# A change to a kernel

A Trainium2 kernel in Tile. Each change is traced through the code before it is run; then its result is given, and at the end why.

## The inputs

From the reference program:

~~~python
D_MODEL = 1024
BATCH = 1
SEQ = 1024
DEPTH = 2
DEC_BATCH = 1
DEC_SEQ = 1024
PAST_LEN = 128
N_EVEN = (DEPTH + 1) // 2
N_ODD = DEPTH // 2
EPS = 1e-5
D_SSD = D_MODEL
SSD_HEAD_DIM = 64
SSD_HEADS = D_SSD // SSD_HEAD_DIM
SSD_GROUPS = 2
SSD_STATE = 64
SSD_CHUNK = 128
D_CONV = 5
CONV_CH = D_SSD + 2 * SSD_GROUPS * SSD_STATE
D_ATT = D_MODEL
DA_HEAD_DIM = 64
DA_HEADS = D_ATT // (2 * DA_HEAD_DIM)
Q_BLOCK = 128
N_BUCKETS = 32
MAX_DISTANCE = 128
IN_AB = D_SSD + CONV_CH + 2 * SSD_HEADS + 4 * D_ATT
D_AB = D_SSD + D_ATT
D_S5 = D_MODEL
S5_GROUP = 16
S5_GROUPS = D_S5 // S5_GROUP
S5_STATE = 64
IN_C = 2 * D_S5
kernel_name = 'hybrid_ssd_diffattn_s5_encoder'
_first_inputs = setup_inputs
_narrow_inputs = setup_inputs
~~~

The reference program's inputs, by name, type and shape:

~~~text
x_prompt: float32 [1, 1024, 1024]
x_sample: float32 [1, 1024, 1024]
norm_w: float32 [2, 1024]
final_norm_w: float32 [1024]
rel_bias: float32 [32, 8]
w_in_ab: float32 [1, 1024, 6432]
conv_w: float32 [1, 5, 1280]
conv_b: float32 [1, 1280]
ssd_dt_bias: float32 [1, 2, 16]
ssd_A_log: float32 [1, 2, 16]
ssd_D: float32 [1, 16]
ssd_norm_w: float32 [1, 1024]
diff_lambda: float32 [1, 4, 64]
diff_subln_w: float32 [1, 128]
w_out_ab: float32 [1, 2048, 1024]
w_in_c: float32 [1, 1024, 2048]
s5_lambda_re: float32 [1, 2, 64, 64]
s5_lambda_im: float32 [1, 2, 64, 64]
s5_log_dt: float32 [1, 2, 64]
s5_B_re: float32 [1, 64, 64, 16]
s5_B_im: float32 [1, 64, 64, 16]
s5_C_re: float32 [1, 2, 64, 16, 64]
s5_C_im: float32 [1, 2, 64, 16, 64]
s5_D: float32 [1, 1024]
w_glu: float32 [1, 1024, 1024]
b_glu: float32 [1, 1024]
w_out_c: float32 [1, 1024, 1024]
~~~

## The kernel

This version passes the check below. Parts that the changes do not touch are left out, as marked.

~~~python
import math
from contextlib import ExitStack, contextmanager
import numpy as np
import concourse.bass as bass
import concourse.bacc as bacc
import concourse.tile as tile
from concourse import mybir
from concourse.bass_utils import run_bass_kernel_spmd
from concourse.masks import make_identity
F32 = mybir.dt.float32
F32R = mybir.dt.float32r
BF16 = mybir.dt.bfloat16
I32 = mybir.dt.int32
AF = mybir.ActivationFunctionType
AL = mybir.AluOpType
AX = mybir.AxisListType
PSUM = bass.MemoryType.PSUM
# ... lines 18 to 23 left out
EPS = 1e-5
VPRIO = 1000000
EVD, EVS, EVG = 5, 6, 8
SLATE = 400
EB, ACOMB = 4, 2
HFAST = True
# ... lines 30 to 36 stand in the diff
def bucket_onehot():
    rel = np.arange(-1023, 1024)
    n = np.abs(rel)
    b = np.where(n < 8, n, 7 + sum((n >= e).astype(np.int64) for e in BUCKET_EDGES))
    b = b + np.where(rel > 0, 16, 0)
    oh = np.zeros((32, TOPL), np.float32)
    oh[b, np.arange(2047)] = 1.0
    return oh
class Kern:
# ... lines 46 to 57 left out
    def nm(self, p):
        self.n += 1
        return f"{p}_{self.n}"
    def dt_(self, shape, name, dt=F32):
        return self.dram.tile(shape, dt, tag=name, name=name)
    def ct(self, shape, name, dt=F32):
        return self.const.tile(shape, dt, tag=name, name=name)
    def psq(self):
        return self.ps.tile([128, 512], F32, tag="q", name=self.nm("q"), bufs=3)
    def psv(self):
        return self.ps.tile([128, 512], F32, tag="pv", name=self.nm("pv"), bufs=1)
    def pst(self):
        return self.ps.tile([128, 512], F32, tag="tr", name=self.nm("tr"), bufs=2)
# ... lines 71 to 85 left out
    def dma(self, out, in_):
        self.nc.sync.dma_start(out=out, in_=in_)
    def mm(self, out, l, r, start, stop):
        self.nc.tensor.matmul(out, lhsT=l, rhs=r, start=start, stop=stop)
    def tt(self, out, a, b, op, eng=None):
        (eng or self.nc.vector).tensor_tensor(out=out, in0=a, in1=b, op=op)
# ... lines 92 to 98 left out
    def act(self, out, in_, func=AF.Copy, **kw):
        self.nc.scalar.activation(out=out, in_=in_, func=func, **kw)
    def tp(self, out, in_, n=128):
        self.nc.tensor.transpose(out, in_, self.ident[:n, :n])
    C4 = dict(ab=2, E=3, G=2, x=2, y=4)
    def c4(self, sp, tag, shape=(128, 1024)):
# ... lines 105 to 110 left out
    def rsqrt(self, pool, src, n, mul, add, extra=None, tag="rs", fast=False):
# ... lines 112 to 117 left out
        if extra is None:
            self.ts(x, src, mul, AL.mult, add, AL.add)
        else:
            self.stt(x, src, mul, extra, AL.mult, AL.add)
        self.ts(i_, x.bitcast(I32), 1, AL.logical_shift_right)
        self.ts(y.bitcast(I32), i_, -1, AL.mult, 0x5F3759DF, AL.add)
        if not fast:
            g = nc.gpsimd
            for _ in range(3):
# ... lines 127 to 132 left out
        for _ in range(3):
# ... lines 134 to 140 left out
    def setup(self):
        nc, i = self.nc, self.i
        self.ones = self.ct([128, 128], "ones")
        nc.gpsimd.memset(self.ones, 1.0)
        def mask(name, cm, pat, base):
            t = self.ct([128, 128], name)
# ... lines 147 to 153 left out
        self.cw = self.ct([128, 10, 5], "cw")
        with nc.allow_non_contiguous_dma(reason="small"):
            for t in range(5):
                self.dma(self.cw[:, :, t], i["conv_w"][0, t].rearrange("(b p) -> p b", p=128))
            self.nw = self.ct([128, 2, 8], "nw")
            for l in range(2):
                self.dma(self.nw[:, l, :], i["norm_w"][l].rearrange("(b p) -> p b", p=128))
            self.snw = self.ct([128, 8], "snw")
            self.dma(self.snw, i["ssd_norm_w"][0].rearrange("(b p) -> p b", p=128))
            self.cb = self.ct([128, 10], "cb")
# ... lines 164 to 166 left out
        self.subw = self.ct([128, 128], "subw")
        self.dma(self.subw, i["diff_subln_w"][0:1, :].to_broadcast([128, 128]))
        self.ts(self.subw, self.subw, 0.5 * (1.0 - (0.8 - 0.6 * math.exp(0.0))), AL.mult)
        self.dtb = self.ct([128, 32], "dtb")
        self.dma(self.dtb, i["ssd_dt_bias"].rearrange("o d h -> o (d h)").to_broadcast([128, 32]))
        self.An = self.ct([128, 32], "An")
        self.dma(self.An, i["ssd_A_log"].rearrange("o d h -> o (d h)").to_broadcast([128, 32]))
        self.act(self.An, self.An, AF.Exp)
        self.ts(self.An, self.An, -1.0, AL.mult)
        self.Dk = self.ct([128, 16], "Dk")
        self.dma(self.Dk, i["ssd_D"].to_broadcast([128, 16]))
        with self.tc.tile_pool(name="lam", bufs=1) as p:
            lq = p.tile([128, 4, 64], F32, tag="lq", name="lq")
            self.dma(lq, i["diff_lambda"].rearrange("o a b -> o (a b)").to_broadcast([128, 256]))
            pr = p.tile([128, 2, 64], F32, tag="pr", name="lpr")
            self.tt(pr, lq[:, 0::2, :], lq[:, 1::2, :], AL.mult)
            sm = p.tile([128, 2], F32, tag="sm", name="lsm")
            nc.vector.reduce_sum(out=sm, in_=pr, axis=AX.X)
            self.act(sm, sm, AF.Exp)
            self.nlam = self.ct([128, 1], "nlam")
            li = 0.8 - 0.6 * math.exp(0.0)
            self.stt(self.nlam, sm[:, 1:2], -li, sm[:, 0:1], AL.add, AL.subtract)
    def setup_bias(self, pool):
# ... lines 190 to 195 left out
        for c in range(4):
            p = self.pst()
            self.mm(p[0:8, :], rb, oh[:, c * 512:(c + 1) * 512], True, True)
# ... lines 199 to 202 left out
        for h in range(8):
            t = self.dt_([128, TOPL], f"tsk{h}")
            self.dma(t, bd[h:h + 1, :].to_broadcast([128, TOPL]))
# ... lines 206 to 209 left out
    def load_w(self, w, c0, k0=0):
        hi, lo = [], []
        for k in range(8):
# ... lines 213 to 217 left out
            self.tt(l, raw, h.bitcast(F32), AL.subtract, self.nc.gpsimd)
            hi.append(h)
            lo.append(l)
        return hi, lo
    def slots(self):
        return [[None, None], [None, None]]
    def slot(self):
        return tuple(self.ap_.tile([128, 4, 512], F32R, tag="act", name=self.nm("ac"), bufs=8)
                     for _ in range(2))
    def load_half(self, sl, th, hf):
        for kq in range(2):
            a = self.slot()
            for n, part in enumerate(a):
# ... lines 231 to 237 left out
    def store_T(self, th, t, kq, hl):
        c = slice((t % 4) * 128, (t % 4) * 128 + 128)
        for n in range(2):
            self.dma(th[n, t // 4][4 * kq:4 * kq + 4, :, c].rearrange("k p t -> p k t"), hl[n].bitcast(F32))
    def store_split(self, src, th, t, kq, scale=1.0, wcol=None):
        hl = [self.ev(F32R).rearrange("p (k t) -> p k t", t=128) for _ in range(2)]
        self.tr_split2(src, hl[0], hl[1], slice(0, 128), scale, wcol, self.psv)
        self.store_T(th, t, kq, hl)
    def mm_fm(self, out, sl, w, cb, hf):
        hi, lo = w
        c = slice(cb * 128, cb * 128 + 128)
        for k in range(8):
            ah, al = sl[k // 4][hf]
            wh, wl = hi[k][:, c], lo[k][:, c]
            self.mm(out, wh, ah[:, k % 4, :], k == 0, False)
            self.mm(out, wh, al[:, k % 4, :], False, False)
            self.mm(out, wl, ah[:, k % 4, :], False, k == 7)
    def mm_tm(self, out, sl, w, t):
        hi, lo = w
# ... lines 257 to 268 left out
    def split(self, p, hi, lo, scale=1.0):
# ... lines 270 to 280 left out
    def tr_split2(self, src, hi, lo, cols, scale=1.0, wcol=None, ps=None):
# ... lines 282 to 336 left out
        pool, bufs = self.cur["ev"]
# ... lines 338 to 342 left out
    def scratch(self, s):
# ... lines 344 to 365 left out
        x1 = self.dt_([1024, 1024], f"x1{s}")
# ... lines 367 to 407 left out
                oT = x["B"] = sp.tile([128, 8, 128], F32, tag="Bt", name=self.nm("Bt"), bufs=1) if b == 8 else x["B"]
# ... lines 409 to 419 left out
    def proj_qk(self, s, sl, d):
        w = self.i["w_in_ab"][0]
        for which, c0 in (("q", Q0), ("k", K0)):
            for blk in range(2):
                ww = self.load_w(w, c0 + blk * 512)
                for cb in range(4):
                    h = blk * 4 + cb
                    for hf in range(2):
                        p = self.psd()
                        self.mm_fm(p, sl, ww, cb, hf)
                        hi, lo = self.ev(F32R), self.ev(F32R)
# ... lines 431 to 436 left out
    def proj_tm(self, s, sl, d, which, c0, nxt=None):
        w = self.i["w_in_ab"][0]
        for nb in range(2):
            ww = self.load_w(w, c0 + nb * 512)
            for t in range(8):
                p = self.psd()
                self.mm_tm(p, sl, ww, t)
                if which == "v":
                    hi, lo = self.ev(F32R), self.ev(F32R)
# ... lines 446 to 460 left out
    def ssd_dt(self, x, d, sp):
        nc = self.nc
        SH = (128, 2, 8, 16)
        def t(n, shape=SH):
            return sp.tile(list(shape), F32, tag="dt_" + n, name=self.nm(n), bufs=1)
# ... lines 466 to 472 left out
        for dr in range(2):
# ... lines 474 to 479 left out
        self.act(ef, ef, AF.Exp, scale=-1.0)
# ... lines 481 to 491 left out
        for dr in range(2):
# ... lines 493 to 505 left out
        for dr in range(2):
            self.tp(p[:, dr * 128:dr * 128 + 128], acs[:, dr].rearrange("p c h -> p (c h)"))
        self.act(aT[:, 0:256], p[:, 0:256])
        for dr in range(2):
# ... lines 510 to 514 left out
        pv = p.rearrange("p (d c h) -> p d c h", d=2, h=16)
        for dr in range(2):
# ... lines 517 to 532 left out
    def ssd(self, s, x, d, sp):
# ... lines 534 to 536 left out
        for c in range(7, 0, -1):
            xc = self.load_x(d, c, sp)
            p = self.ssd_state(x, xc, c, 1, sp)
            pv = p.rearrange("p (h e) -> p h e", e=64)
# ... lines 541 to 551 left out
        for c in range(8):
            xc = self.load_x(d, c, sp)
            ct = slice(c * 128, c * 128 + 128)
            M = []
            for g in range(2):
                hs = slice(8 * g, 8 * g + 8)
                gr = slice(64 * g, 64 * g + 64)
                AB = []
# ... lines 560 to 564 left out
                E = AB[1]
# ... lines 566 to 575 left out
                G = []
                for dr in range(2):
                    gt = self.c4(sp, "G", (128, 8, 128))
                    self.tt(gt, P[:, dr, :].unsqueeze(1).to_broadcast([128, 8, 128]),
                            B4(x["dt"][:, dr, c, hs], 128), AL.mult, nc.gpsimd)
                    G.append(gt)
                self.tt(G[0], G[0], G[1], AL.add, nc.gpsimd)
                self.tt(E, E, G[0], AL.mult)
                M.append(E)
# ... lines 585 to 592 left out
            for dr, Hs in ((0, Hf), (1, Hbc)):
# ... lines 594 to 596 left out
                for g in range(2):
                    gr = slice(64 * g, 64 * g + 64)
                    hs = slice(8 * g, 8 * g + 8)
                    yo = self.psq()
                    self.mm(yo, x["CT"][gr, ct], Hs[gr], True, True)
# ... lines 602 to 608 left out
            for g in range(2):
                yd = self.psq()
                for h in range(8):
                    self.mm(yd[:, h * 64:h * 64 + 64], M[g][:, h, :], xc[:, 8 * g + h, :], True, True)
                hs = slice(8 * g, 8 * g + 8)
                self.tt(y[:, hs], y[:, hs], yd.rearrange("p (h e) -> p h e", e=64), AL.add)
            if c < 7:
                p = self.ssd_state(x, xc, c, 0, sp)
                pv = p.rearrange("p (h e) -> p h e", e=64)
                Hn = sp.tile([128, 8, 64], F32, tag="Hf", name=self.nm("Hf"), bufs=2)
                if c == 0:
                    nc.vector.tensor_copy(out=Hn, in_=pv)
                else:
                    self.tt(Hn, Hf, B4(x["cd"][:, 0, c], 64), AL.mult)
                    self.tt(Hn, Hn, pv, AL.add)
# ... lines 624 to 632 left out
    def ssd_out(self, ys, c, yf, zt, sp):
# ... lines 634 to 637 left out
        for kq in range(2):
            hl = [sp.tile([128, 4, 128], F32R, tag="yhl", name=self.nm("yhl"), bufs=2) for _ in range(2)]
            pt = self.pst().rearrange("p (k t) -> p k t", t=128)
            for k in range(4):
                self.tp(pt[:, k, :], yf[:, (kq * 4 + k) * 128:(kq * 4 + k) * 128 + 128])
            for k in range(4):
                wc = self.snw[:, kq * 4 + k:kq * 4 + k + 1]
                self.act(hl[0][:, k, :], pt[:, k, :], AF.Copy, scale=wc)
                self.stt(hl[1][:, k, :], pt[:, k, :], wc, hl[0][:, k, :].bitcast(F32), AL.mult, AL.subtract)
            self.store_T(ys, c, kq, hl)
        yield
    def head(self, s, h, d, hp):
        nc = self.nc
        nb, hc = h // 4, slice((h % 4) * 128, (h % 4) * 128 + 128)
# ... lines 652 to 665 left out
        for half in range(2):
# ... lines 667 to 673 left out
            for blk in range(2):
                b = half * 2 + blk
                qc = slice(b * 256, b * 256 + 256)
# ... lines 677 to 689 left out
                for t2 in range(2):
                    t = b * 2 + t2
                    cq = slice(t2 * 128, t2 * 128 + 128)
                    E = []
                    st = hp.tile([128, 8], F32, tag="st", name=self.nm("st"), bufs=4)
                    for m in (1, 0):
                        e = hp.tile([128, 1024], F32, tag="e", name=self.nm("e"), bufs=EB)
                        x0 = 896 - 128 * t - w0
                        for kh in range(2):
                            sp = self.psq()
                            kc = slice(kh * 512, kh * 512 + 512)
                            self.mm(sp, Q[m][:, cq], Kt[m][:, kc], True, False)
                            self.mm(sp, Ql[:, m, cq], Kt[m][0:64, kc], False, True)
                            nc.vector.tensor_tensor_reduce(
                                out=e[:, kc], in0=sp, in1=Tb[:, x0 + kh * 512:x0 + kh * 512 + 512], op0=AL.add,
                                op1=AL.min, scale=1.0, scalar=3.0e38 if kh == 0 else st[:, m:m + 1],
                                accum_out=st[:, m:m + 1] if kh == 0 else st[:, 2 + m:3 + m])
                        self.act(e, e, AF.Exp, scale=-1.0, bias=st[:, 2 + m:3 + m],
                                 accum_out=s0[:, t:t + 1] if m == 0 else st[:, 4:5])
                        E.append(e)
                    e1, e0 = E
                    nc.vector.reciprocal(out=st[:, 5:6], in_=st[:, 4:5])
                    self.stt(st[:, 4:5], s0[:, t:t + 1], self.nlam, st[:, 5:6], AL.mult, AL.mult)
                    if t % 2 < ACOMB:
                        self.act(e1, e1, AF.Copy, scale=st[:, 4:5])
                        self.tt(e0, e0, e1, AL.add, nc.gpsimd)
                    else:
                        self.stt(e0, e1, st[:, 4:5], e0, AL.mult, AL.add)
                    for q in range(2):
                        self.tr_split(e0, q, wT["h", q], wT["l", q], cq)
                    if blk == 0 and t2 == 0:
                        self.flush()
                    yield 5.0
                pv = self.psv()
                for kt in range(8):
# ... lines 725 to 727 left out
                    self.mm(pv[:, 0:256], vh, wh, kt == 0, False)
                    self.mm(pv[:, 0:256], vh, wl, False, False)
                    self.mm(pv[:, 0:256], vl, wh, False, kt == 7)
                oT = hp.tile([128, 256], F32, tag="oT", name=self.nm("oT"), bufs=1)
                self.act(oT, pv[:, 0:256])
                po = self.psv()
                for t2 in range(2):
                    self.tp(po[:, t2 * 128:t2 * 128 + 128], oT[:, t2 * 128:t2 * 128 + 128])
                for t2 in range(2):
                    self.sumsq(po[:, t2 * 128:t2 * 128 + 128], ssq[:, blk * 2 + t2:blk * 2 + t2 + 1])
# ... lines 738 to 742 left out
    def head_out(self, ya, h, half, oall, ssq, s0, gt, hp):
# ... lines 744 to 747 left out
        self.tt(oall, oall, r.unsqueeze(2).to_broadcast([128, 4, 128]), AL.mult)
        self.tt(oall, oall, gt, AL.mult)
        yield
        py = self.psv()
# ... lines 752 to 760 left out
    def out0(self, s, d, part, x, sl1=None):
        sl = self.load_slots(d[("ys", "ya")[part]])
        if part == 1:
            ss = self.io.tile([128, 2, 8], F32, tag="oss", name=self.nm("oss"), bufs=2)
            r = [None, None]
            nxt = self.norm_rows(sl1, lambda t: d["x1", t], self.nw[:, 1, :],
                                 lambda t: r[t // 4][:, t % 4:t % 4 + 1], self.psv if s == 1 else None)
        for nb in range(2):
            c = slice(nb * 512, nb * 512 + 512)
            ww = self.load_w(self.i["w_out_ab"][0], nb * 512, part * 1024)
            for t in range(8):
# ... lines 772 to 780 left out
                self.dma(d["x1", t][:, c], o)
                self.sumsq(o, ss[:, nb, t:t + 1])
                if nb == 1:
                    if t % 4 == 3:
                        h = slice(t - 3, t + 1)
                        self.tt(ss[:, 0, h], ss[:, 0, h], ss[:, 1, h], AL.add)
                        r[t // 4] = self.rsqrt(self.io, ss[:, 0, h], 4, 1.0 / D, EPS, tag="or", fast=True)
                    if t >= 5:
                        nxt.pop(0)()
        if part == 1:
            self.queue += nxt
    def s5_setup(self, p):
# ... lines 793 to 824 stand in the diff
        self.tt(th, li, st, AL.mult)
        MG = 12582912.0
        self.ts(n, th, 1.0 / (2 * math.pi), AL.mult, MG, AL.add)
        self.ts(n, n, -MG, AL.add)
        c1 = 6.28125
        c2 = float(np.float32(int((2 * math.pi - c1) * 2 ** 21) / 2.0 ** 21))
# ... lines 831 to 835 left out
        q2, sn, cs = v(), v(), v()
# ... lines 837 to 841 left out
        poly(sn, [-1 / 39916800.0, 1 / 362880.0, -1 / 5040.0, 1 / 120.0, -1 / 6.0])
        self.stt(sn, sn, 1.0, r, AL.add, AL.mult)
        poly(cs, [-1 / 3628800.0, 1 / 40320.0, -1 / 720.0, 1 / 24.0, -0.5])
        self.ts(cs, cs, 1.0, AL.add)
        for _ in range(2):
            t2 = v()
            self.tt(t2, sn, cs, AL.mult)
# ... lines 849 to 874 stand in the diff
            self.tt(cs, sn, sn, AL.mult)
            self.ts(c8 if k_ == 2 else cs, cs, -2.0, AL.mult, 1.0, AL.add)
            self.ts(s8 if k_ == 2 else sn, t2, 2.0, AL.mult)
        den, nr, cr, ci = v(), v(), v(), v()
        self.tt(den, lr, lr, AL.mult)
        self.tt(t1, li, li, AL.mult)
        self.tt(den, den, t1, AL.add)
        nc.vector.reciprocal(out=den, in_=den)
        self.ts(nr, ar, -1.0, AL.add)
        self.tt(t1, nr, lr, AL.mult)
        self.tt(t2, ai, li, AL.mult)
        self.tt(cr, t1, t2, AL.add)
        self.tt(cr, cr, den, AL.mult)
        self.tt(t1, ai, lr, AL.mult)
        self.tt(t2, nr, li, AL.mult)
        self.tt(ci, t1, t2, AL.subtract)
# ... lines 891 to 930 stand in the diff
        nc.gpsimd.memset(Dc, 0.0)
        for j in range(4):
            nc.vector.tensor_copy(out=eye[32 * j:32 * j + 16, :], in_=self.ident[0:16, 0:16])
        with nc.allow_non_contiguous_dma(reason="small"):
            for j in range(4):
                for a in range(2):
                    g0 = 32 * a + 16 * (j % 2) + j // 2
                    src = bass.AP(tensor=i["s5_D"].tensor, offset=i["s5_D"].offset + g0 * 16, ap=[[1, 16], [32, 8]])
                    self.dma(Dc[32 * j:32 * j + 16, 8 * a:8 * a + 8], src)
        Kd = self.dt_([64, 16, 240], "Kseq")
        self.MIN = [self.dt_([128, 2, 4, 128], f"MIN{k_}") for k_ in range(16)]
# ... lines 942 to 978 stand in the diff
                for x in range(4):
                    self.tp(pp[:, x * 128:x * 128 + 128],
                            G[x // 2, x % 2][:, k_].rearrange("p t c -> p (t c)"))
                if pg % 2 == 0:
                    ms = t("ms", (128, 2, 512), bufs=2)
                self.act(ms[:, pg % 2], pp)
# ... lines 985 to 1005 stand in the diff
                    KA = t("KA", (128, 8, 240), bufs=2)
                KS = KA[:, qi % 8]
                self.act(KS[:, 0:128], pk_[:, 128:256])
                self.act(KS[:, 128:240], pk_[:, 16:128])
                m = KS[:, 112:128]
                self.tt(m, pk_[:, 0:16], m, AL.add)
                self.stt(m, eye, Dc[:, qi:qi + 1], m, AL.mult, AL.add)
                if qi % 8 == 7:
                    kv = Kd.rearrange("(a g q j) c x -> a j g c q x", a=2, g=2, q=8)
                    for j in range(4):
                        self.dma(kv[qi // 8, j // 2, j % 2], KA[32 * j:32 * j + 16])
        self.T = [self.dt_([16, 128, 2, 128], f"T{a}") for a in range(2)]
        for a in range(2):
            for gp in range(2):
                for tt in range(8):
                    g0 = 32 * a + 16 * gp
                    self.dma(self.T[a][:, tt * 16:tt * 16 + 16, gp, :],
                             Kd[g0:g0 + 16, :, (7 - tt) * 16:(7 - tt) * 16 + 128])
    def proj_1(self, s, d, sl):
        for blk in range(4):
            ww = self.load_w(self.i["w_in_c"][0], blk * 512)
            for t in range(8):
# ... lines 1028 to 1030 left out
                rows = slice(t * 128, t * 128 + 128)
# ... lines 1032 to 1034 left out
                    else:
                        self.silu2(p, o)
                if blk < 2:
                    self.dma(d["u", blk][rows], o)
                else:
                    self.dma(d["zc", blk - 2][rows], o)
# ... lines 1041 to 1070 stand in the diff
        for t in range(8):
            if t % 2 == 0:
                r2 = self.ev()
            r = r2[:, t % 2 * 256:t % 2 * 256 + 256]
            self.dma(r.rearrange("p (g f) -> p g f", g=2), rows[t][:, :, q * 128:q * 128 + 128])
            self.act(u[:, :, t, :], r.rearrange("p (g c) -> p g c", c=16))
        return u.rearrange("p g t c -> p g (t c)")
    def s5_turn(self, U, xs):
        for x in xs:
            p = self.pst()
            for k in range(4):
                self.tp(p[:, k * 128:k * 128 + 128], U[:, 4 * x + k, :])
            self.act(U[:, 4 * x:4 * x + 4, :].rearrange("p g x -> p (g x)"), p)
    def s5_pair(self, pg, k, U, sp):
        nc = self.nc
        mi = sp.tile([128, 4, 128], F32, tag="mi", name=self.nm("mi"), bufs=MB)
        self.dma(mi, self.MIN[pg // 2][:, pg % 2])
# ... lines 1088 to 1124 stand in the diff
        for k in range(8):
            gi = q * 8 + k
            pg = a * 16 + gi
            X = self.s5_pair(pg, k, U, sp)
            if k % 4 == 0:
                ps = [self.psq(), self.psq()]
            mo = sp.tile([128, 4, 128], F32, tag="mo", name=self.nm("mo"), bufs=MB)
            self.dma(mo, self.MOUT[pg // 4][:, pg % 4])
# ... lines 1133 to 1145 stand in the diff
                    self.act(w, ps[gp], AF.Square, scale=math.sqrt(0.044715))
                    self.stt(w, w, 1.0, ps[gp], AL.add, AL.mult)
                    self.act(w, w, AF.Tanh, scale=math.sqrt(2.0 / math.pi))
                    self.stt(hq[gp][:, :, (k - 3) * 16:(k + 1) * 16], w.rearrange("p (t f) -> p t f", t=8), 1.0,
                             ps[gp].rearrange("p (t f) -> p t f", t=8), AL.add, AL.mult)
            for f in between.pop(k, ()):
                f()
        hrow = d["h"][a].rearrange("(c t) f -> c t f", t=8)
        for gp in range(2):
            f0 = gp * 256 + q * 128
            self.dma(hrow[:, :, f0:f0 + 128], hq[gp])
        def late(gp, hf):
            kf = a * 4 + gp * 2 + q
            p = self.pst()
            for t4 in range(4):
                self.tp(p[:, t4 * 128:t4 * 128 + 128], hq[gp][:, hf * 4 + t4, :])
            hl = [self.ev(F32R), self.ev(F32R)]
            self.split(p, hl[0], hl[1], 0.5)
            for n in range(2):
# ... lines 1165 to 1174 stand in the diff
        for un in range(4):
            nxt = []
            between = {1 + i: [f] for i, f in enumerate(late)}
            if un < 3:
                between.setdefault(INK, []).append(lambda: nxt.append(self.s5_in((un + 1) // 2, (un + 1) % 2, d, sp)))
                for x in range(4):
                    between.setdefault(4 + x, []).append(lambda x=x: self.s5_turn(nxt[0], [x]))
            late = self.s5_unit(un // 2, un % 2, U, d, sp, between)
            if nxt:
                U = nxt[0]
        for f in late:
            f()
    def glu(self, s, d, big=None):
# ... lines 1188 to 1191 left out
        if big:
            sy = [[tuple(big.tile([128, 4, 512], F32R, tag="yc", name=self.nm("yc"), bufs=8) for _ in range(2))
                   for _ in range(2)] for _ in range(2)]
        late = []
        def store(y, t, nb):
            if big:
                c = slice((t % 4) * 128, (t % 4) * 128 + 128)
# ... lines 1199 to 1201 left out
        for nb in range(2):
            bg = ld()
            self.dma(bg, self.i["b_glu"][0:1, nb * 512:nb * 512 + 512].to_broadcast([128, 512]))
# ... lines 1205 to 1223 left out
    def keep(self):
        a = [self.ap_.tile([128, 4, 512], F32, tag="act", name=self.nm("kp"), bufs=8) for _ in range(5)]
        r = [t[:, j, :] for t in a for j in range(4)]
        return r[0:8], r[8:16], r[16:18]
    def out1(self, s, d, out, sl=None, keep=None):
        sl = sl or self.load_slots(d["yc"])
        rows = d["x1"].rearrange("(c t) f -> t c f", t=8)
# ... lines 1231 to 1233 left out
        for nb in range(2):
            c = slice(nb * 512, nb * 512 + 512)
            ww = self.load_w(self.i["w_out_c"][0], nb * 512)
            if nb == 1:
                for x in range(2):
                    fw.append(keep[2][x] if keep else self.ev())
                    self.dma(fw[x], self.i["final_norm_w"][x * 512:x * 512 + 512].unsqueeze(0)
                             .to_broadcast([128, 512]))
            for t in range(8):
# ... lines 1243 to 1251 left out
                else:
# ... lines 1253 to 1255 left out
                    x0 = keep[0][t] if keep else self.ev()
                    if not keep:
                        self.dma(x0, d["x2", 0][t])
                    for x, xx in ((0, x0), (1, x2)):
# ... lines 1260 to 1262 left out
    def result(g):
        while True:
# ... lines 1265 to 1269 left out
    def drain(g):
        for _ in g:
            pass
    def run(self):
# ... lines 1274 to 1290 left out
        def V(name, f, bufs=0):
# ... lines 1292 to 1317 left out
        rx = self.ct([128, 8], "rx")
# ... lines 1319 to 1328 left out
        sl0, sl1, h0, h1 = (self.slots() for _ in range(4))
        self.ident = self.ct([128, 128], "ident")
# ... lines 1331 to 1365 left out
def build(nc, names_shapes, out_shapes):
    ins = {n: nc.dram_tensor(f"in_{n}_dram", sh, F32, kind="ExternalInput").ap() for n, sh in names_shapes}
    outs = [nc.dram_tensor(f"out_{i}_dram", sh, F32, kind="ExternalOutput").ap()
            for i, sh in enumerate(out_shapes)]
# ... lines 1370 to 1382 left out
~~~

## The check

Each version is built for the chip and then run in the instruction-level simulator with its race detector on. The run must end, and the outputs must be finite and agree with the reference within bounds. A version can fail by a data race, a semaphore race, a deadlock, NaN or inf, wrong values, a read of memory that it has not written, or a refusal by the build. The simulator fills memory that was never written with NaN and refuses most reads of bytes that still belong to an earlier tile. Tile gives a tile its slot at its first write; tiles of one tag take their slots in the order in which the code first writes them, while other ready work may be reordered; a deadlock over slots is found when the kernel is built. The race detector takes semaphore waits and drains, with what follows from them, as order. Queue order serves between TensorE's matmuls and transposes, except in the row-tile case below; on another engine it does not order a compute instruction's write after an earlier compute instruction's read, whatever the distance. It also counts as data races, when nothing orders them, two engines on one PSUM bank and 32-partition quadrant, reads included; two matmuls from different row tiles of one tiling mode into one bank and quadrant; and two Pool instructions in which different Q7 cores both read or both write the same 16 partitions, the cores being counted from each operand's start partition. A wait on an engine's compute instruction covers its earlier compute instructions. Most reads of SBUF or PSUM bytes last written under another tensor's name are refused, padding included.

## Change 1, to the kernel above

~~~diff
--- before.py
+++ after.py
@@ -30,7 +30,8 @@
 WB, WR = 18, 4
 TOPL = 2048
 TENG = (0, 1)
-SENG = (0, 1, 1, 0, 0)
+MENG = (0, 1)
+SENG = (0, 0, 1, 1, 0, 0)
 MB, TB, BB, HB, XB, INK = 2, 3, 3, 3, 3, 1
 Z0, X0, DT0, Q0, K0, V0, G0 = 0, 1024, 2304, 2336, 3360, 4384, 5408
 BUCKET_EDGES = (8, 12, 16, 23, 32, 46, 64, 91)
@@ -793,32 +794,25 @@
         nc, i = self.nc, self.i
         def t(n, shape, dt=F32, bufs=1):
             return p.tile(list(shape), dt, tag="m_" + n, name=self.nm(n), bufs=bufs)
-        def by_pair(src_ps, dst):
-            for gp in range(2):
-                for dr in range(2):
-                    nc.vector.tensor_copy(
-                        out=dst[64 * gp:64 * gp + 64, dr, :].rearrange("p (a b) -> p a b", a=2),
-                        in_=src_ps[:, dr * 64:dr * 64 + 64].rearrange("p (a g b) -> p a g b", a=2, g=2)[:, :, gp, :])
         lam = {}
         for n in ("re", "im"):
             raw = t("lraw", (128, 64))
             self.dma(raw, i["s5_lambda_" + n][0].rearrange("d g p -> (d g) p"))
             pp = self.pst()
             self.tp(pp[0:64, 0:128], raw)
-            lam[n] = t("lam" + n, (128, 2, 32))
-            by_pair(pp[0:64, :], lam[n])
+            lam[n] = t("lam" + n, (128, 64))
+            for dr in range(2):
+                nc.vector.tensor_copy(out=lam[n][64 * dr:64 * dr + 64, :], in_=pp[0:64, dr * 64:dr * 64 + 64])
         lr, li = lam["re"], lam["im"]
-        ldt = t("ldt", (128, 128))
-        self.dma(ldt, i["s5_log_dt"].rearrange("o d g -> o (d g)").to_broadcast([128, 128]))
-        st = t("st", (128, 2, 32))
-        for gp in range(2):
-            r = slice(64 * gp, 64 * gp + 64)
-            self.act(st[r].rearrange("p d (a b) -> p d a b", a=2),
-                     ldt[r].rearrange("p (d a g b) -> p d a g b", d=2, a=2, g=2)[:, :, :, gp, :], AF.Exp)
+        ldt = t("ldt", (128, 64))
+        for dr in range(2):
+            self.dma(ldt[64 * dr:64 * dr + 64], i["s5_log_dt"][:, dr, :].to_broadcast([64, 64]))
+        st = t("st", (128, 64))
+        self.act(st, ldt, AF.Exp)
         k = [0]
         def v():
             k[0] += 1
-            return t(f"v{k[0]}", (128, 2, 32))
+            return t(f"v{k[0]}", (128, 64))
         mag, th, r, n = v(), v(), v(), v()
         self.tt(mag, lr, st, AL.mult)
         self.act(mag, mag, AF.Exp)
@@ -849,26 +843,35 @@
             self.tt(cs, sn, sn, AL.mult)
             self.ts(cs, cs, -2.0, AL.mult, 1.0, AL.add)
             self.ts(sn, t2, 2.0, AL.mult)
-        pw = [t("pwr", (128, 2, 32, 9)), t("pwi", (128, 2, 32, 9))]
-        nc.gpsimd.memset(pw[0][:, :, :, 0], 1.0)
-        nc.gpsimd.memset(pw[1][:, :, :, 0], 0.0)
-        ar, ai = pw[0][:, :, :, 1], pw[1][:, :, :, 1]
+        pw = [t("KA", (128, 8, 240), bufs=2).rearrange("p a b -> p (a b)")[:, 0:576].rearrange("p (g e) -> p g e", e=9)
+              for _ in range(2)]
+        nc.gpsimd.memset(pw[0][:, :, 0], 1.0)
+        nc.gpsimd.memset(pw[1][:, :, 0], 0.0)
+        ar, ai = pw[0][:, :, 1], pw[1][:, :, 1]
         self.tt(ar, mag, cs, AL.mult)
         self.tt(ai, mag, sn, AL.mult)
         t1, t2 = v(), v()
         for e in range(2, 9):
-            br, bi = pw[0][:, :, :, e - 1], pw[1][:, :, :, e - 1]
+            br, bi = pw[0][:, :, e - 1], pw[1][:, :, e - 1]
             self.tt(t1, br, ar, AL.mult)
             self.tt(t2, bi, ai, AL.mult)
-            self.tt(pw[0][:, :, :, e], t1, t2, AL.subtract)
+            self.tt(pw[0][:, :, e], t1, t2, AL.subtract)
             self.tt(t1, br, ai, AL.mult)
             self.tt(t2, bi, ar, AL.mult)
-            self.tt(pw[1][:, :, :, e], t1, t2, AL.add)
-        self.r8 = self.ct([128, 2, 32], "r8")
+            self.tt(pw[1][:, :, e], t1, t2, AL.add)
+        pwi = [t("pgr", (128, 64, 8)), t("pgi", (128, 64, 8))]
+        pwo = [t("phr", (128, 64, 9)), t("phi", (128, 64, 9))]
+        f, b = slice(0, 64), slice(64, 128)
+        for x in range(2):
+            self.act(pwi[x][f], pw[x][f, :, 7::-1])
+            self.act(pwi[x][b], pw[x][b, :, 0:8])
+            self.act(pwo[x][f], pw[x][f])
+            self.act(pwo[x][b], pw[x][b, :, ::-1])
+        self.r8 = self.ct([128, 64], "r8")
         self.tt(self.r8, mag, mag, AL.mult)
         for _ in range(2):
             self.tt(self.r8, self.r8, self.r8, AL.mult)
-        self.w8 = [self.ct([128, 2, 32], f"w8{x}") for x in range(2)]
+        self.w8 = [self.ct([128, 64], f"w8{x}") for x in range(2)]
         c8, s8 = self.w8
         for k_ in range(3):
             self.tt(t2, sn, cs, AL.mult)
@@ -891,40 +894,30 @@
         self.tt(ci, ci, den, AL.mult)
         Bt = {}
         for n in ("re", "im"):
-            Bt[n] = t("B" + n, (128, 32, 16))
-            src = i["s5_B_" + n][0].rearrange("(a g b) p c -> a g p b c", a=2, g=2)
+            Bt[n] = t("ms", (128, 2, 512), bufs=2).rearrange("p a b -> p (a b)").rearrange("p (g c) -> p g c", c=16)
             with nc.allow_non_contiguous_dma(reason="small"):
-                for a in range(2):
-                    for g in range(2):
-                        self.dma(Bt[n][64 * g:64 * g + 64, 16 * a:16 * a + 16, :], src[a, g])
+                for dr in range(2):
+                    self.dma(Bt[n][64 * dr:64 * dr + 64], i["s5_B_" + n][0].rearrange("g p c -> p g c"))
         Ct = {}
         for n in ("re", "im"):
-            Ct[n] = t("C" + n, (128, 2, 32, 16))
+            Ct[n] = t("C" + n, (128, 64, 16))
             for dr in range(2):
                 raw = t("craw", (128, 8, 64), bufs=2)
                 self.dma(raw, i["s5_C_" + n][0, dr].rearrange("(o g) c p -> (g c) o p", g=8))
                 for o in range(8):
                     pp = self.pst()
                     self.tp(pp[0:64, 0:128], raw[:, o])
-                    a, gp, b8 = o // 4, (o // 2) % 2, o % 2
-                    p0 = 16 * a + 8 * b8
-                    nc.vector.tensor_copy(out=Ct[n][64 * gp:64 * gp + 64, dr, p0:p0 + 8, :],
+                    nc.vector.tensor_copy(out=Ct[n][64 * dr:64 * dr + 64, 8 * o:8 * o + 8, :],
                                           in_=pp[0:64, 0:128].rearrange("p (g c) -> p g c", c=16))
-        bb = [t("bbr", (128, 2, 33, 16)), t("bbi", (128, 2, 33, 16))]
-        for x in range(2):
-            nc.gpsimd.memset(bb[x][:, :, 32, :], 0.0)
-        tb = t("tb", (128, 32, 16))
-        for dr in range(2):
-            crb = cr[:, dr, :].unsqueeze(2).to_broadcast([128, 32, 16])
-            cib = ci[:, dr, :].unsqueeze(2).to_broadcast([128, 32, 16])
-            o = bb[0][:, dr, 0:32, :]
-            self.tt(o, Bt["re"], crb, AL.mult)
-            self.tt(tb, Bt["im"], cib, AL.mult)
-            self.tt(o, o, tb, AL.subtract)
-            o = bb[1][:, dr, 0:32, :]
-            self.tt(o, Bt["im"], crb, AL.mult)
-            self.tt(tb, Bt["re"], cib, AL.mult)
-            self.tt(o, o, tb, AL.add)
+        bb = [t("bbr", (128, 65, 16)), t("bbi", (128, 65, 16))]
+        tb = t("tb", (128, 64, 16))
+        crb, cib = (x.unsqueeze(2).to_broadcast([128, 64, 16]) for x in (cr, ci))
+        for x, (p0, p1, op) in enumerate((("re", "im", AL.subtract), ("im", "re", AL.add))):
+            nc.gpsimd.memset(bb[x][:, 64, :], 0.0)
+            o = bb[x][:, 0:64, :]
+            self.tt(o, Bt[p0], crb, AL.mult)
+            self.tt(tb, Bt[p1], cib, AL.mult)
+            self.tt(o, o, tb, op)
         eye = t("eye", (128, 16))
         nc.gpsimd.memset(eye, 0.0)
         Dc = t("Dc", (128, 16))
@@ -942,37 +935,33 @@
         self.MOUT = [self.dt_([128, 4, 4, 128], f"MOUT{k_}") for k_ in range(8)]
         NP = 4
         for q in range(32 // NP):
-            pr = slice(q * NP, q * NP + NP)
+            g0 = 32 * (q // 4) + NP * (q % 4)
             G, Hm = {}, {}
-            for dr in range(2):
-                def pwk(x, lo, n, rev):
-                    ap = pw[x][:, dr, pr, lo:lo + n]
-                    if rev:
-                        ap = ap[:, :, ::-1]
-                    return ap.unsqueeze(3).to_broadcast([128, NP, n, 16])
-                eng = nc.vector
+            for gp in range(2):
+                pr = slice(g0 + 16 * gp, g0 + 16 * gp + NP)
+                eng = nc.gpsimd if MENG[gp] else nc.vector
                 for ri in range(2):
-                    G[dr, ri] = t(f"G{dr}{ri}", (128, NP, 8, 16))
-                    Hm[dr, ri] = t(f"H{dr}{ri}", (128, NP, 9, 16))
-                tg = t(f"tg{dr}", (128, NP, 9, 16))
-                bbv = [bb[x][:, dr, pr, :].unsqueeze(2).to_broadcast([128, NP, 8, 16]) for x in range(2)]
-                pk = [pwk(x, 0, 8, dr == 0) for x in range(2)]
+                    G[gp, ri] = t(f"G{gp}{ri}", (128, NP, 8, 16))
+                    Hm[gp, ri] = t(f"H{gp}{ri}", (128, NP, 9, 16))
+                tg = t(f"tg{gp}", (128, NP, 9, 16))
+                bbv = [bb[x][:, pr, :].unsqueeze(2).to_broadcast([128, NP, 8, 16]) for x in range(2)]
+                pk = [pwi[x][:, pr, :].unsqueeze(3).to_broadcast([128, NP, 8, 16]) for x in range(2)]
                 g_ = tg[:, :, 0:8, :]
-                self.tt(G[dr, 0], bbv[0], pk[0], AL.mult, eng)
+                self.tt(G[gp, 0], bbv[0], pk[0], AL.mult, eng)
                 self.tt(g_, bbv[1], pk[1], AL.mult, eng)
-                self.tt(G[dr, 0], G[dr, 0], g_, AL.subtract, eng)
-                self.tt(G[dr, 1], bbv[0], pk[1], AL.mult, eng)
+                self.tt(G[gp, 0], G[gp, 0], g_, AL.subtract, eng)
+                self.tt(G[gp, 1], bbv[0], pk[1], AL.mult, eng)
                 self.tt(g_, bbv[1], pk[0], AL.mult, eng)
-                self.tt(G[dr, 1], G[dr, 1], g_, AL.add, eng)
-                cv = [Ct[n][:, dr, pr, :].unsqueeze(2).to_broadcast([128, NP, 9, 16]) for n in ("re", "im")]
-                pk = [pwk(x, 0, 9, dr == 1) for x in range(2)]
-                self.tt(Hm[dr, 0], cv[0], pk[0], AL.mult, eng)
+                self.tt(G[gp, 1], G[gp, 1], g_, AL.add, eng)
+                cv = [Ct[n][:, pr, :].unsqueeze(2).to_broadcast([128, NP, 9, 16]) for n in ("re", "im")]
+                pk = [pwo[x][:, pr, :].unsqueeze(3).to_broadcast([128, NP, 9, 16]) for x in range(2)]
+                self.tt(Hm[gp, 0], cv[0], pk[0], AL.mult, eng)
                 self.tt(tg, cv[1], pk[1], AL.mult, eng)
-                self.tt(Hm[dr, 0], Hm[dr, 0], tg, AL.subtract, eng)
-                self.tt(Hm[dr, 1], cv[0], pk[1], AL.mult, eng)
+                self.tt(Hm[gp, 0], Hm[gp, 0], tg, AL.subtract, eng)
+                self.tt(Hm[gp, 1], cv[0], pk[1], AL.mult, eng)
                 self.tt(tg, cv[1], pk[0], AL.mult, eng)
-                self.tt(Hm[dr, 1], Hm[dr, 1], tg, AL.add, eng)
-                self.nc.scalar.mul(out=Hm[dr, 1], in_=Hm[dr, 1], mul=-1.0)
+                self.tt(Hm[gp, 1], Hm[gp, 1], tg, AL.add, eng)
+                self.nc.scalar.mul(out=Hm[gp, 1], in_=Hm[gp, 1], mul=-1.0)
             for k_ in range(NP):
                 pg = q * NP + k_
                 pp = self.pst()
@@ -985,21 +974,22 @@
                 if pg % 2 == 1:
                     self.dma(self.MIN[pg // 2].rearrange("p g a b -> p (g a b)"), ms.rearrange("p g a -> p (g a)"))
             for x in range(4):
-                dr, ri = x // 2, x % 2
-                hv = Hm[dr, ri][:, :, 1:9, :] if dr == 0 else Hm[dr, ri][:, :, 0:8, :]
-                self.dma(self.MOUT[q][:, :, x, :], hv.rearrange("p k a b -> p k (a b)"))
+                for dr in range(2):
+                    r = slice(64 * dr, 64 * dr + 64)
+                    self.dma(self.MOUT[q][r, :, x, :],
+                             Hm[x // 2, x % 2][r, :, 1 - dr:9 - dr, :].rearrange("p k a b -> p k (a b)"))
             yield 8.0
             for qq in range(NP // 2):
                 pk_ = self.pst()
-                for j in range(4):
-                    k_, gp = 2 * qq + j // 2, j % 2
-                    rr = slice(64 * gp, 64 * gp + 64)
-                    for dr in range(2):
+                for dr in range(2):
+                    rr = slice(64 * dr, 64 * dr + 64)
+                    for j in range(4):
+                        k_, gp = 2 * qq + j // 2, j % 2
+                        g = g0 + 16 * gp + k_
                         for ri in range(2):
-                            hv = Hm[dr, ri][rr, k_, 0:8, :] if dr == 0 else Hm[dr, ri][rr, k_, 1:9, :]
-                            lv = bb[ri][rr, dr, q * NP + k_:q * NP + k_ + 2, :]
                             self.mm(pk_[32 * j:32 * j + 32, dr * 128:dr * 128 + 128],
-                                    lv.rearrange("p a b -> p (a b)"), hv.rearrange("p a b -> p (a b)"),
+                                    bb[ri][rr, g:g + 2, :].rearrange("p a b -> p (a b)"),
+                                    Hm[gp, ri][rr, k_, dr:8 + dr, :].rearrange("p a b -> p (a b)"),
                                     ri == 0, ri == 1)
                 qi = q * (NP // 2) + qq
                 if qi % 8 == 0:
@@ -1041,30 +1031,28 @@
                 self.tick()
     def s5_turns(self, p):
         self.TAB = self.dt_([128, 32, 2, 2, 128], "TAB")
-        for dr in range(2):
-            for a in range(4):
-                pr = slice(8 * a, 8 * a + 8)
-                eng = TENG[dr] and self.nc.gpsimd or self.nc.vector
-                tab = p.tile([128, 2, 8, 128], F32, tag=f"tab{dr}", name=self.nm("tab"), bufs=2)
-                tmp = p.tile([128, 2, 8, 64], F32, tag=f"tmp{dr}", name=self.nm("tmp"), bufs=1)
-                T = tab if dr == 0 else tab[:, :, :, ::-1]
-                for x in range(2):
-                    self.act(T[:, x, :, 0], self.w8[x][:, dr, pr])
-                n = 1
-                while n < 128:
-                    wr, wi = (T[:, x, :, n - 1].unsqueeze(2).to_broadcast([128, 8, n]) for x in range(2))
-                    br, bi = T[:, 0, :, 0:n], T[:, 1, :, 0:n]
-                    u, v = tmp[:, 0, :, 0:n], tmp[:, 1, :, 0:n]
-                    orr, oi = T[:, 0, :, n:2 * n], T[:, 1, :, n:2 * n]
-                    self.tt(u, bi, wi, AL.mult, eng)
-                    self.tt(orr, br, wr, AL.mult, eng)
-                    self.tt(orr, orr, u, AL.subtract, eng)
-                    self.tt(v, bi, wr, AL.mult, eng)
-                    self.tt(oi, br, wi, AL.mult, eng)
-                    self.tt(oi, oi, v, AL.add, eng)
-                    n *= 2
-                for x in range(2):
-                    self.dma(self.TAB[:, pr, x, dr, :], tab[:, x])
+        for g8 in range(8):
+            eng = self.nc.gpsimd if TENG[g8 % 2] else self.nc.vector
+            T = p.tile([128, 2, 8, 128], F32, tag=f"tab{g8 % 2}", name=self.nm("tab"), bufs=2)
+            tmp = p.tile([128, 2, 8, 64], F32, tag=f"tmp{g8 % 2}", name=self.nm("tmp"), bufs=1)
+            for x in range(2):
+                self.act(T[:, x, :, 0], self.w8[x][:, 8 * g8:8 * g8 + 8])
+            n = 1
+            while n < 128:
+                wr, wi = (T[:, x, :, n - 1].unsqueeze(2).to_broadcast([128, 8, n]) for x in range(2))
+                br, bi = T[:, 0, :, 0:n], T[:, 1, :, 0:n]
+                u, v = tmp[:, 0, :, 0:n], tmp[:, 1, :, 0:n]
+                orr, oi = T[:, 0, :, n:2 * n], T[:, 1, :, n:2 * n]
+                self.tt(u, bi, wi, AL.mult, eng)
+                self.tt(orr, br, wr, AL.mult, eng)
+                self.tt(orr, orr, u, AL.subtract, eng)
+                self.tt(v, bi, wr, AL.mult, eng)
+                self.tt(oi, br, wi, AL.mult, eng)
+                self.tt(oi, oi, v, AL.add, eng)
+                n *= 2
+            p0 = 16 * (g8 // 4) + 8 * (g8 % 2)
+            for x in range(2):
+                self.dma(self.TAB[:, p0:p0 + 8, x, (g8 // 2) % 2, :], T[:, x])
     def s5_in(self, a, q, d, sp):
         u = sp.tile([128, 16, 8, 16], F32, tag="u", name=self.nm("u"), bufs=2)
         rows = d["u", a].rearrange("(c t) (g f) -> t c g f", t=8, g=2)
@@ -1088,37 +1076,35 @@
         tab = sp.tile([128, 2, 2, 128], F32, tag="tab", name=self.nm("tab"), bufs=TB)
         self.dma(tab, self.TAB[:, pg])
         p = self.pst()
-        for gp in range(2):
-            for x in range(4):
-                self.mm(p[64 * gp:64 * gp + 64, x * 128:x * 128 + 128], mi[:, x, 64 * gp:64 * gp + 64],
-                        U[:, 8 * gp + k, :], True, True)
+        for x in range(4):
+            self.mm(p[:, x * 128:x * 128 + 128], mi[:, x, :], U[:, 8 * (x // 2) + k, :], True, True)
         b = sp.tile([128, 2, 2, 128], F32, tag="b", name=self.nm("b"), bufs=BB)
         m = sp.tile([128, 2, 2, 128], F32, tag="m", name=self.nm("m"), bufs=BB)
         cs, sn = (tab[:, x].unsqueeze(2).to_broadcast([128, 2, 2, 128]) for x in range(2))
         G, E = nc.gpsimd, SENG
         e = lambda i: G if E[i] else None
-        if E[0]:
-            self.act(b.rearrange("p d r c -> p (d r c)"), p)
-            pv = b
-        else:
-            pv = p.rearrange("p (d r c) -> p d r c", d=2, r=2)
-        self.tt(m, pv, sn, AL.mult, e(0))
-        self.tt(b, pv, cs, AL.mult, e(0))
-        self.tt(b[:, :, 0], b[:, :, 0], m[:, :, 1], AL.add, e(1))
-        self.tt(b[:, :, 1], b[:, :, 1], m[:, :, 0], AL.subtract, e(1))
-        for dr in range(2):
-            r8 = self.r8[:, dr, pg:pg + 1].to_broadcast([128, 128])
+        pv = p.rearrange("p (x c) -> p x c", c=128)
+        bv = b.rearrange("p g r c -> p (g r) c")
+        self.act(bv[0:64], pv[0:64])
+        self.act(bv[64:128], pv[64:128, :, ::-1])
+        self.tt(m, b, sn, AL.mult, e(0))
+        self.tt(b, b, cs, AL.mult, e(1))
+        self.tt(b[:, :, 0], b[:, :, 0], m[:, :, 1], AL.add, e(2))
+        self.tt(b[:, :, 1], b[:, :, 1], m[:, :, 0], AL.subtract, e(2))
+        for gp in range(2):
+            g = 32 * (pg // 16) + 16 * gp + pg % 16
+            r8 = self.r8[:, g:g + 1].to_broadcast([128, 128])
             for x in range(2):
-                o, i = m[:, dr, x], b[:, dr, x]
-                if dr == 1:
-                    o, i = o[:, ::-1], i[:, ::-1]
-                nc.vector.tensor_tensor_scan(out=o, data0=r8, data1=i, initial=0.0, op0=AL.mult, op1=AL.add)
+                nc.vector.tensor_tensor_scan(out=m[:, gp, x], data0=r8, data1=b[:, gp, x], initial=0.0,
+                                             op0=AL.mult, op1=AL.add)
+        self.tt(b, m, sn, AL.mult, e(3))
+        self.tt(m, m, cs, AL.mult, e(4))
+        self.tt(m[:, :, 0], m[:, :, 0], b[:, :, 1], AL.subtract, e(5))
+        self.tt(m[:, :, 1], m[:, :, 1], b[:, :, 0], AL.add, e(5))
         X = self.X[pg % len(self.X)]
-        self.tt(b, m, sn, AL.mult, e(2))
-        self.tt(m, m, cs, AL.mult, e(3))
-        x0, x1 = (X[:, x, 1:257].rearrange("p (d c) -> p d c", d=2) for x in range(2))
-        self.tt(x0, m[:, :, 0], b[:, :, 1], AL.subtract, e(4))
-        self.tt(x1, m[:, :, 1], b[:, :, 0], AL.add, e(4))
+        mv, Xv = (t.rearrange("p g r c -> p (g r) c") for t in (m, X))
+        self.act(Xv[0:64, :, 1:128], mv[0:64, :, 0:127])
+        self.act(Xv[64:128, :, 0:127], mv[64:128, :, 126::-1])
         return X
     def s5_unit(self, a, q, U, d, sp, between):
         hq = [sp.tile([128, 8, 128], F32, tag="hq", name=self.nm("hq"), bufs=HB) for _ in range(2)]
@@ -1133,13 +1119,10 @@
             tm = sp.tile([128, 2, 128], F32, tag="tm", name=self.nm("tm"), bufs=MB)
             self.dma(tm, self.T[a][gi])
             for gp in range(2):
-                rr = slice(64 * gp, 64 * gp + 64)
                 o = ps[gp].rearrange("p (t k c) -> p k t c", t=8, k=4)[:, k % 4]
                 self.mm(o, U[:, 8 * gp + k, :], tm[:, gp, :], True, False)
-                for dr in range(2):
-                    for ri in range(2):
-                        self.mm(o, X[rr, ri, 130 * dr:130 * dr + 128], mo[rr, 2 * dr + ri, :], False,
-                                dr == 1 and ri == 1)
+                for ri in range(2):
+                    self.mm(o, X[:, gp, ri, :], mo[:, 2 * gp + ri, :], False, ri == 1)
             if k % 4 == 3:
                 for gp in range(2):
                     w = self.ev()
@@ -1165,10 +1148,10 @@
                 self.dma(d["hg"][n, hf][kf], hl[n].bitcast(F32))
         return [lambda gp=gp, hf=hf: late(gp, hf) for gp in range(2) for hf in range(2)]
     def s5(self, d, sp):
-        self.X = [sp.tile([128, 2, 258], F32, tag=f"X{x}", name=self.nm("X"), bufs=1) for x in range(XB)]
+        self.X = [sp.tile([128, 2, 2, 128], F32, tag=f"X{x}", name=self.nm("X"), bufs=1) for x in range(XB)]
         for X in self.X:
-            for x in range(2):
-                self.nc.gpsimd.memset(X[:, :, 257 * x:257 * x + 1], 0.0)
+            self.nc.gpsimd.memset(X[0:64, :, :, 0], 0.0)
+            self.nc.gpsimd.memset(X[64:128, :, :, 127], 0.0)
         U = self.s5_in(0, 0, d, sp)
         self.s5_turn(U, range(4))
         late = []
~~~

### Trace

1. Hunks in order.
- Constants: new `MENG`; `SENG` grows to six entries.
- `s5_setup` head: layout changes from partitions = (gp, state), free = (dr, pair) to partitions = (dr, state), free = 64 groups; touches `lam`, `ldt`, `st`, `v()`.
- `pw` moves into tag `m_KA` (bufs=2); new `pwi`, `pwo`; `r8`, `w8` become [128,64].
- `Bt` moves into tag `m_ms` (bufs=2); `Ct` [128,64,16]; `bb` [128,65,16]; `tb` [128,64,16].
- G/Hm loop indexed by gp; gp=1 runs on GpSimd.
- `MOUT` stores split by partition half; `pk_` matmuls (tag `tr`) reordered, dr outermost.
- `s5_turns`: eight blocks of 8 groups, no reversal.
- `s5_pair`: full-width matmuls, ScalarE evacuation, `X` written by ScalarE.
- `s5_unit`: K=128 matmuls on `X[:, gp, ri, :]`.
- `s5`: `X` [128,2,2,128], new memsets.

2. Do the borrowed tags run out of slots? `m_KA` has two slots; `pw[0]` and `pw[1]` take both at their memsets. Their last readers are the `ar`, `ai` uses in `nr`, `cr`, `ci` and the copies into `pwi`/`pwo`. None of these depends on a later `KA` tile. The first real `KA` is written at qi=0, after these in code order, so a slot is free by then. `m_ms`: `Bt["re"]` and `Bt["im"]` take both slots and are last read in the `bb` loop. The first `ms` (pg=0) needs `G`, which needs `bb`. No cycle in either tag. Sizes: `pw` uses 576 of 1920 columns; `Bt` uses 1024 of 1024 as 64×16.

3. Is any borrowed byte read before it is written under its name? `pw[x]` column 0 comes from the memset, column 1 from `ar`/`ai`, and columns 2..8 from the e loop, over all 64 groups and 128 partitions. `pw[x][f, :, 7::-1]` reads columns 7..0 (8 elements, matching `pwi`); `[b, :, ::-1]` reads 8..0 (9 elements). `Bt` is filled by two DMAs, partitions 0-63 and 64-127, full width. `bb[x][:, 64, :]` is memset, and g+2 reaches at most 65: at q=7, g0=32+12=44, gp=1, k_=3, g=63, rows 63:65. All reads are covered.

4. Space in the `s5_setup` pool. Added per partition: `pwi` 2×2048, `pwo` 2×2304, `tb` +2048, 10752 B in all. Removed: `pwr`/`pwi` 4608, `Bre`/`Bim` 4096, `ldt` 256, `bb` 2×64. Net growth is under 2 KiB; the pool total cannot be formed from the printed lines.

5. G/Hm on GpSimd. With `MENG[1]=1`, the operands `bb`, `pwi`, `Ct`, `pwo`, `tg`, `G`, `Hm` are all in SBUF and start at partition 0 across 128 partitions. Each Q7 core stays on its own 16 partitions, and no PSUM operand appears. Index check: q=0 gives pr 0:4 and 16:20; q=5 gives g0=36, pr 36:40 and 52:56. Pair pg=4q+k_=20+k_ has a=1, b=4+k_, and group 32+16gp+4+k_, which agrees.

6. The `pk_` matmuls. `pk_ = self.pst()` is one [128,512] fp32 tile, 2048 B per partition, so one bank. Operands are `bb[ri][rr, ...]` and `Hm[gp, ri][rr, ...]` with `rr = slice(64 * dr, 64 * dr + 64)`: K=64, M=32. The Trainium skill, "TensorE: Matmul & The Clock Gate", takes the row tile from the operands' start partition and the column tile from the output's. For q=0, qq=0:
- dr=0, row tile 0: j=0 writes `pk_[0:32, 0:128]` twice, j=1 `[32:64]`, j=2 `[64:96]`, j=3 `[96:128]`.
- dr=1, row tile 64: j=0 writes `pk_[0:32, 128:256]` twice, then quadrants 1, 2, 3.

Before the change the row tile followed `gp = j % 2`, so quadrant j was written from one row tile only: quadrants 0 and 2 from row 0, quadrants 1 and 3 from row 64. Now every quadrant of the bank receives matmuls from row tile 0 and then from row tile 64, all in the same 64×32 tiling mode.

7. Does anything order the dr=1 matmuls after the dr=0 ones on that quadrant? The loop body holds only `self.mm`; the columns 0:128 and 128:256 are disjoint, and no other engine touches `pk_` until the `self.act(KS[:, 0:128], pk_[:, 128:256])` after the loop. Two TensorE instructions on one tile get queue order only, and the check does not accept queue order across row tiles. Six matmuls lie between the dr=0 and dr=1 writes to quadrant 0, but distance is neither a wait nor a drain. The waits on these matmuls are for their inputs: `bb` from VectorE and GpSimd, `Hm` finished by `scalar.mul`. All are produced without depending on any `pk_` matmul, and the dr=1 matmuls read the same `bb` and `Hm` tiles as dr=0. No wait chain passes through a dr=0 matmul. The Trainium skill, "PSUM — Partial Sum Buffer", says that different row tiles must not access one bank at once, that software has to synchronise them, and that two such writes to one bank and quadrant raise the collision. This is an unordered pair at the first `pk_` tile and on all 16 of them.

8. Accumulation flags on the same matmuls: each (dr, j) group is `ri == 0` start, `ri == 1` stop, issued back to back. The dr=1 start clears bits on quadrant j after the dr=0 group has closed, and data is kept. Values would be right in queue order.

9. `s5_turns`. g8=3 covers groups 24..31: a=0, gp=1, b=8..15; `p0 = 0 + 8 = 8`, `(3 // 2) % 2 = 1`. g8=7: p0=24, gp=1, groups 56..63. All 32×2×2 entries of `TAB` are written.

10. `s5_pair`. Four K=128, M=128 matmuls go into one bank, each start and stop; `mi[:, x]` with x=2gp+ri pairs with `U[:, 8*(x//2)+k]`. Only ScalarE reads `p`. With `SENG` index 2 and 3 on GpSimd, `b`, `m`, `tab` are SBUF at partition 0. The upper half is reversed on entry, so a forward scan and an unreversed `tab` serve dr=1. On exit `X[64:, c] = m[126-c]`, the state of chunk 127-(126-c) = c+1; the lower half gives chunk c-1. Columns 0 (lower) and 127 (upper) keep their memset zeros, so all of `X` is defined.

11. GpSimd memsets in `s5`: `X[0:64, :, :, 0]` and `X[64:128, :, :, 127]` write disjoint partitions of one tile. The next tile's memsets repeat those ranges on another tensor. No 16 partitions of the same bytes are written by two cores.

12. `s5_unit`. All matmuls into `ps[gp]` are now K=128 from row 0; `mo[r, 2gp+ri]` holds powers 1..8 for dr=0 (`1:9`) and 8..1 for dr=1 (`0:8` of the reversed `pwo`), as before.

13. Weighing. Slots, coverage and indices close in steps 2, 3, 5 and 9 to 12. Space growth is small and cannot be totalled. The fault that the printed lines show is step 7: row tiles 0 and 64 write the same bank and quadrant of `pk_` with only queue order between them, on every schedule, inside `s5_setup` before any S5 output exists. The forecast is a data race reported as a PSUM bank conflict.

Verdict before the run: it fails with a data race (chance of passing: 7 in 100).

### Result

The version failed with a data race.

~~~text
PsumBankConflict: PSUM bank conflict (core 0): PE WRITE(tr_769_4769) and the earlier PE WRITE(tr_769_4769) both use PSUM bank 5, partitions 0-31, and nothing orders them: the earlier instruction is PE instruction #493 and engine PE is only synchronized with PE instructions through #489. PSUM collision: two Tensor Engine matmuls from different row tiles (stationary operands at SBUF partitions 0 and 64, tiling mode 64x32) write the same PSUM bank quadrant (partitions 0-31 and 0-31) without ordering. The PE array runs different row tiles of one tiling mode concurrently; on trn2 this is NRT error 1004 (PSUM_COLLISION) at 4 or more fp32 columns per matmul and silently wrong sums at 1-2 columns.
Prior Instruction I-4771 :  PE Matmult out=[dt.float32@tr_769_4769_set:[[512, 32], [1, 128]]] in=[dt.float32@H01_756_4700_set:[[576, 64], [1, 128]], dt.float32@bbi_749_4646_set:[[1040, 64], [1, 32]]] start_tensor_calc=False stop_tensor_calc=True tile_size=(64, 32) tile_position=(0, 0) 
Current Instruction I-4778 :  PE Matmult out=[dt.float32@tr_769_4769_set+128:[[512, 32], [1, 128]]] in=[dt.float32@H00_754_4698_set+36880:[[576, 64], [1, 128]], dt.float32@bbr_748_4645_set+66560:[[1040, 64], [1, 32]]] start_tensor_calc=True stop_tensor_calc=False tile_size=(64, 32) tile_position=(64, 0) 
~~~

## Trying a fix

Step 7 found this: I-4771 (row tile 0) and I-4778 (row tile 64) write bank 5, partitions 0-31 of `pk_`, unordered. Each `dr` needs its own bank. Separately, step 11 misses `X[64:128]`: Pool cores counted from 64 meet full-width Pool writes on those partitions.

~~~diff
--- before.py
+++ after.py
@@ -981,5 +981,5 @@
             yield 8.0
             for qq in range(NP // 2):
-                pk_ = self.pst()
+                pk_ = [self.pst(), self.pst()]
                 for dr in range(2):
                     rr = slice(64 * dr, 64 * dr + 64)
@@ -988,5 +988,5 @@
                         g = g0 + 16 * gp + k_
                         for ri in range(2):
-                            self.mm(pk_[32 * j:32 * j + 32, dr * 128:dr * 128 + 128],
+                            self.mm(pk_[dr][32 * j:32 * j + 32, 0:128],
                                     bb[ri][rr, g:g + 2, :].rearrange("p a b -> p (a b)"),
                                     Hm[gp, ri][rr, k_, dr:8 + dr, :].rearrange("p a b -> p (a b)"),
@@ -996,8 +996,8 @@
                     KA = t("KA", (128, 8, 240), bufs=2)
                 KS = KA[:, qi % 8]
-                self.act(KS[:, 0:128], pk_[:, 128:256])
-                self.act(KS[:, 128:240], pk_[:, 16:128])
+                self.act(KS[:, 0:128], pk_[1][:, 0:128])
+                self.act(KS[:, 128:240], pk_[0][:, 16:128])
                 m = KS[:, 112:128]
-                self.tt(m, pk_[:, 0:16], m, AL.add)
+                self.tt(m, pk_[0][:, 0:16], m, AL.add)
                 self.stt(m, eye, Dc[:, qi:qi + 1], m, AL.mult, AL.add)
                 if qi % 8 == 7:
@@ -1152,5 +1152,5 @@
         for X in self.X:
             self.nc.gpsimd.memset(X[0:64, :, :, 0], 0.0)
-            self.nc.gpsimd.memset(X[64:128, :, :, 127], 0.0)
+            self.nc.gpsimd.memset(X[:, :, :, 127], 0.0)
         U = self.s5_in(0, 0, d, sp)
         self.s5_turn(U, range(4))
~~~

Each bank now receives one row tile per quadrant, and its reuse waits for the readers. Both `tr` slots are live together; a tile held across a yield in left-out code could deadlock, but none is printed. The wider memset starts at partition 0, so Pool cores keep their own partitions; ScalarE later overwrites column 127 below 64. The extra zeros change no value. A further hidden fault remains the main risk, but passing is likelier. Chance of passing: 77 in 100.

The patched version passed the check.

The run confirms that one PSUM tile per `dr` cures the conflict in the simulator; the patched version was not run on a chip. "Each `dr` needs its own bank" is stricter than the rule: a wait or a drain between the two row tiles would also order them. The try left a deadlock over the two `tr` slots to left-out code; that the patched version was built settles it.

The memset hunk was not tested alone, and the need for it is not proven. The check's rule names partitions, and full-width Pool writes are printed, such as `self.tt(b[:, :, 0], b[:, :, 0], m[:, :, 1], AL.add, e(2))`. Neither a run nor the printed lines show one of them unordered against the original memset. The hunk only adds zeros that ScalarE overwrites.

## Why change 1 failed

The rule is in the Trainium skill, "PSUM — Partial Sum Buffer": different row tiles must not write one bank and quadrant unsynchronized. The check does not take queue order as that synchronization. Before the change `rr` followed `gp = j % 2`, so each quadrant of `pk_` had a single row tile. By that page, overlapping writes of 4 or more fp32 columns raise error 1004 on trn2; these write 128 (chip not run).

The trace in hindsight. Steps 6 and 7 decided it, and the message names the pair that they describe.

Step 7 is false in three clauses. The first is "`Hm` finished by `scalar.mul`". Only `Hm[gp, 1]` is; `Hm[gp, 0]` ends with the `AL.subtract` on `eng`. The second is "All are produced without depending on any `pk_` matmul": it holds at q=0 only, because `t(f"H{gp}{ri}", (128, NP, 9, 16))` has one slot, so from q=1 the writes of `Hm` wait for the `pk_` matmuls of the previous q that read it. Those matmuls write earlier `pk_` tiles, so they put no order between the dr=0 and dr=1 matmuls of one tile, and the finding is unaffected. The third is "The waits on these matmuls are for their inputs": the first write of a tile also waits for its `tr` slot. That wait is for the users of earlier tiles, so it does not order the two either.

Step 4 left the pool total open because it depends on left-out lines; the build accepted the kernel, which settles space and the slot question of step 2. Step 11 tests for two cores on the same bytes, while the check's rule names the same 16 partitions, so its test is too narrow to clear the upper memset of `X`. No run named that line.

To carry over. For K<128 matmuls, above all when a layout change alters which loop index picks the start partition of their operands, list the row tiles that write each PSUM bank and quadrant. If two row tiles of one tiling mode share one, disjoint columns and queue order do not protect it; give each its own quadrant or PSUM tile, or put a wait or a drain between them.
